# A change to a kernel

A Trainium2 kernel in Tile for eight cores. Each change is traced through the code before it is run; then its result is given, and at the end why.

## The inputs

From the reference program:

~~~python
D_MODEL = 2048
BATCH = 1
SEQ = 256
DEPTH = 2
CTX_LEN = 256
GRID_W = 64
W_A = 1024
HEAD_DIM = 64
N_HEADS = W_A // HEAD_DIM
W_B = 1024
POOL_WINDOWS = (2, 4, 8, 16)
N_POOL_GROUPS = len(POOL_WINDOWS)
POOL_GROUP_W = W_B // N_POOL_GROUPS
R_DECAY = 64
R_ICLR = 64
R_VRES = 32
NORM_EPS = 1e-6
GN_EPS = HEAD_DIM * 1e-5
OFF_RKV = 0
OFF_POOL = OFF_RKV + 3 * W_A
OFF_GATE_A = OFF_POOL + W_B
OFF_GATE_B = OFF_GATE_A + W_A
OFF_DECAY = OFF_GATE_B + W_B
OFF_ICLR = OFF_DECAY + 2 * R_DECAY
OFF_MERGE = OFF_ICLR + 2 * R_ICLR
IN_WIDTH = OFF_MERGE + 2 * D_MODEL
kernel_name = 'hybrid_bi_rwkv7_multipool_prefix_dit'
~~~

The reference program's inputs, by name, type and shape, before any split over the cores:

~~~text
x: bfloat16 [1, 256, 2048]
c: bfloat16 [1, 2048]
ctx: bfloat16 [1, 256, 2048]
c_ctx: bfloat16 [2048]
ada_w: bfloat16 [2, 2048, 6144]
ada_b: bfloat16 [2, 6144]
norm_g: bfloat16 [2, 2048]
w_in: bfloat16 [2, 2048, 10496]
tok_mu: bfloat16 [2, 3, 1024]
decay_w0: bfloat16 [2, 2, 1024]
decay_lora_b: bfloat16 [2, 2, 64, 1024]
iclr_a0: bfloat16 [2, 2, 1024]
iclr_lora_b: bfloat16 [2, 2, 64, 1024]
key_k: bfloat16 [2, 1024]
key_a: bfloat16 [2, 2, 1024]
bonus_rk: bfloat16 [2, 2, 16, 64]
gn_w: bfloat16 [2, 1024]
gn_b: bfloat16 [2, 1024]
vres_v0: bfloat16 [1, 1024]
vres_lora_a: bfloat16 [1, 2048, 32]
vres_lora_b: bfloat16 [1, 32, 1024]
pool_w: bfloat16 [2, 4, 256, 256]
pool_scale: bfloat16 [2, 1024]
w_out_a: bfloat16 [2, 1024, 2048]
w_out_b: bfloat16 [2, 1024, 2048]
w_out: bfloat16 [2, 2048, 2048]
final_g: bfloat16 [2048]
~~~

## The kernel

This version passes the check below.

~~~python
import math
from itertools import chain
import ml_dtypes
import numpy as np
import concourse.bass as bass
import concourse.tile as tile
from concourse import mybir
from concourse.kernels.custom_comms.mesh import tile_mesh_allgather_device
F32 = mybir.dt.float32
BF = mybir.dt.bfloat16
I32 = mybir.dt.int32
ALU = mybir.AluOpType
ACT = mybir.ActivationFunctionType
RG = [list(range(8))]
CSIG = math.exp(-0.5)
OFF_RKV, OFF_POOL, OFF_GA, OFF_GB, OFF_DEC, OFF_ICLR, OFF_MRG = 0, 3072, 4096, 5120, 6144, 6272, 6400
ALL8 = ("core_a", "core_b", "hbm")
CTX, LAT = 0, 1
def input_shard_spec():
    return {
        "ada_b": (None, None),
        "norm_g": (None, ALL8),
        "tok_mu": (None, None, ALL8),
        "decay_w0": (None, None, ALL8),
        "decay_lora_b": (None, None, None, ALL8),
        "iclr_a0": (None, None, ALL8),
        "iclr_lora_b": (None, None, None, ALL8),
        "key_k": (None, ALL8),
        "key_a": (None, None, ALL8),
        "bonus_rk": (None, None, ALL8, None),
        "gn_w": (None, ALL8),
        "gn_b": (None, ALL8),
        "vres_v0": (None, ALL8),
        "vres_lora_b": (None, None, ALL8),
        "pool_w": (None, ("core_a", "core_b"), None, "hbm"),
        "pool_scale": (None, ALL8),
        "w_out_a": (None, None, ALL8),
        "w_out_b": (None, None, ALL8),
        "w_out": (None, None, ALL8),
        "final_g": (ALL8,),
    }
def _tables():
    p = np.arange(128)[:, None] % 64
    f = np.arange(64)[None, :]
    eye = (p == f).astype(np.float32)
    m = [2.0 * (f < p), 2.0 * (f > p), f >= p, f <= p]
    for s in (1, 2, 4, 8, 16, 32):
        m.append(eye - 1.0 * ((p // (2 * s) == f // (2 * s)) & (p // s != f // s)))
    m.append(eye)
    masks = np.concatenate([np.asarray(a, np.float32) for a in m], axis=1)
    ident = np.eye(128, dtype=np.float32)
    blk = np.kron(np.eye(2), np.ones((64, 64))).astype(np.float32)
    ones = np.ones((128, 128), np.float32)
    blk2 = np.kron(np.eye(2), np.ones((64, 1))).astype(np.float32)
    cb = np.concatenate([masks, ident, blk, ones, blk2], axis=1).astype(ml_dtypes.bfloat16)
    pm = np.zeros((8, 256, 256), np.float32)
    for c in range(8):
        win = (2, 4, 8, 16)[c // 2]
        left = win // 2
        for t in range(256):
            lo, hi = max(t - left, 0), min(t + win - left, 256)
            pm[c, lo:hi, t] += 1.0 / (hi - lo)
            pm[c, t, t] -= 1.0
    pm = pm.reshape(8, 2, 128, 256).transpose(0, 2, 1, 3)
    return cb, np.ascontiguousarray(pm).astype(ml_dtypes.bfloat16)
def kernel(tc: tile.TileContext, ins: dict, outs: list) -> None:
    nc = tc.nc
    V, S, G, T = nc.vector, nc.scalar, nc.gpsimd, nc.tensor
    out = outs[0]
    pid = nc.sync.partition_id()
    vpid = nc.vector.partition_id()
    q4 = vpid // 2
    off_lat = nc.vector.snap(67 + (2 * (q4 % 2) - 1 - 65 * (q4 // 2) + 130 * (q4 // 3)))
    off_ctx = nc.vector.snap(1 + (2 * (vpid // 4) - 1))
    cbn, pmn = _tables()
    d_cb = nc.inline_tensor(cbn, name="tab_cb")
    d_pm = nc.inline_tensor(pmn, name="tab_pm")
    from contextlib import ExitStack
    es = ExitStack()
    with es:
        cp = es.enter_context(tc.sbuf_pool(name="const", bufs=1))
        wp = es.enter_context(tc.sbuf_pool(name="wts", bufs=1))
        xp = es.enter_context(tc.sbuf_pool(name="xn", bufs=1))
        sp = es.enter_context(tc.sbuf_pool(name="work", bufs=1))
        pmm = es.enter_context(tc.psum_pool(name="pmm", bufs=2))
        psc = es.enter_context(tc.psum_pool(name="psc", bufs=3))
        def tl(name, shape=(128, 256), dt=F32, tag=None, pool=None, bufs=None):
            kw = {} if bufs is None else {"bufs": bufs}
            return (pool or sp).tile(list(shape), dt, name=name, tag=tag or name, **kw)
        def ps1(name, shape, dt=F32):
            return psc.tile(list(shape), dt, name=name, tag="ps")
        def ps2(name, shape):
            return psc.tile(list(shape), F32, name=name, tag="ps2", bufs=1)
        def load(dst, src, eng=None):
            (eng or nc.sync).dma_start(out=dst, in_=src)
        cb = cp.tile([128, 11 * 64 + 386], BF, name="cb")
        load(cb[:, 704:1090], d_cb[:, 704:1090], nc.scalar)
        tdum = cp.tile([1, 2], F32, name="tdum")
        V.memset(tdum[:], 0.0)
        S.activation(tdum[:], tdum[:], ACT.Tanh)
        mk = [cb[:, 64 * i:64 * i + 64] for i in range(11)]
        Ls, Us, Ui, Li = mk[:4]
        lev = dict(zip((1, 2, 4, 8, 16, 32), mk[4:10]))
        id64 = mk[10]
        ident, blk, ones, blk2 = cb[:, 704:832], cb[:, 832:960], cb[:, 960:1088], cb[:, 1088:1090]
        hld = []
        for st in range(2):
            src = (ins["ctx"], ins["x"])[st]
            xo = tl(f"xo{st}", (128, 2, 256), BF)
            load(xo[:], src[0, :, bass.ds(pid * 256, 256)].rearrange("(t p) c -> p t c", p=128))
            hld.append(xo)
        ct = cp.tile([32, 128], BF, name="ct")
        load(ct[0:16, :], ins["c_ctx"].rearrange("(k p) -> k p", p=128))
        load(ct[16:32, :], ins["c"].rearrange("b (k p) -> (b k) p", p=128))
        adaw = {}
        def load_ada(l, js, gate=None):
            for j in js:
                w = wp.tile([128, 16, 256], BF, name="w8", tag="w8", bufs=5)
                if gate is not None:
                    V.tensor_copy(w[0:1, 0, 0:1], gate)
                load(w[:], ins["ada_w"][l, :, bass.ds(pid * 256 + j * 2048, 256)].rearrange("(k p) c -> p k c", p=128))
                adaw[l, j] = w
        load_ada(0, (1, 0))
        vts = [cp.tile([128, 128], BF, name=f"vt{i}") for i in range(2)]
        for i in range(2):
            V.memset(vts[i][:], 0.0)
        rows, nrow = {}, [0, 64]
        def vrow(name, n, src, i=1, eng=nc.gpsimd):
            load(vts[i][nrow[i] - 64 * i:nrow[i] - 64 * i + n, :], src, eng)
            rows[name] = nrow[i]
            nrow[i] += n
        for l in range(2):
            av = ins["ada_b"][l:l + 1, :].rearrange("l (j r q p) -> r (l j) q p", j=3, r=8, q=2, p=128)
            vrow(f"ab{l}", 6, av[bass.ds(pid, 1)].rearrange("o j q p -> (o j) q p"), 0, nc.sync)
        vrow("ng", 4, ins["norm_g"].rearrange("l (k p) -> (l k) p", p=128), 0, nc.scalar)
        vrow("w0", 4, ins["decay_w0"].rearrange("l j c -> (l j) c"))
        vrow("a0", 4, ins["iclr_a0"].rearrange("l j c -> (l j) c"))
        vrow("mu", 6, ins["tok_mu"].rearrange("l j c -> (l j) c"))
        vrow("kk", 2, ins["key_k"][:, :])
        vrow("ka", 4, ins["key_a"].rearrange("l j c -> (l j) c"))
        vrow("rk", 4, ins["bonus_rk"].rearrange("l j h c -> (l j) (h c)"))
        vrow("gw", 2, ins["gn_w"][:, :])
        vrow("gb", 2, ins["gn_b"][:, :])
        vrow("v0", 1, ins["vres_v0"][:, :])
        vrow("ps", 2, ins["pool_scale"][:, :])
        vrow("fg", 2, ins["final_g"].rearrange("(k p) -> k p", p=128))
        W = {}
        def load_w(l, name, src, n, gate=None):
            w = wp.tile([128, 16, n], BF, name=f"w{n}", tag="w8" if n == 256 else "w4", bufs=5 if n == 256 else 6)
            if gate is not None:
                V.tensor_copy(w[0:1, 0, 0:1], gate)
            load(w[:], src.rearrange("(k p) c -> p k c", p=128))
            W[l, name] = w
        lora = {}
        def load_lora(l):
            lw = tl("lorw", (128, 2, 128), BF, tag=f"lorw{l}")
            load(lw[:, 0, :], ins["decay_lora_b"][l].rearrange("d r c -> (d r) c"), nc.scalar)
            load(lw[:, 1, :], ins["iclr_lora_b"][l].rearrange("d r c -> (d r) c"), nc.scalar)
            lora[l] = lw
        def load_vl():
            wl = wp.tile([128, 16, 32], BF, name="wl", tag="wl", bufs=1)
            load(wl[:], ins["vres_lora_a"][0].rearrange("(k p) c -> p k c", p=128))
            lb = cp.tile([32, 128], BF, name="vlb")
            load(lb[:], ins["vres_lora_b"][0], nc.scalar)
            W[1, "vl"], W[1, "vlb"] = wl, lb
        def load_in(l, names, gate=None):
            wi = ins["w_in"]
            for nm in names:
                if nm == "dec":
                    load_w(l, nm, wi[l, :, OFF_DEC:OFF_DEC + 256], 256, gate)
                elif nm == "pool":
                    load_w(l, nm, wi[l, :, bass.ds((pid // 2) * 256 + OFF_POOL, 256)], 256, gate)
                    pw = tl("pwt", (128, 2, 128), BF, tag=f"pwt{l}")
                    load(pw[:], ins["pool_w"][l, 0].rearrange("(q p) o -> p q o", p=128), nc.scalar)
                    W[l, "pw"] = pw
                elif nm in ("m0", "m1"):
                    load_w(l, nm, wi[l, :, bass.ds(pid * 256 + (OFF_MRG + 2048 * int(nm[1])), 256)], 256, gate)
                else:
                    o = {"k": 1024, "v": 2048, "r": 0, "gb": OFF_GB, "ga": OFF_GA}[nm]
                    load_w(l, nm, wi[l, :, bass.ds(pid * 128 + o, 128)], 128, gate)
        def load_out(l, gate=None):
            woa = wp.tile([128, 2, 8, 256], BF, name="woa", tag="woa", bufs=1)
            wof = wp.tile([128, 16, 256], BF, name="wof", tag="wof", bufs=1)
            if gate is not None:
                V.tensor_copy(woa[0:1, 0, 0, 0:1], gate)
                V.tensor_copy(wof[0:1, 0, 0:1], gate)
            load(woa[:, 1], ins["w_out_b"][l].rearrange("(k p) c -> p k c", p=128))
            load(woa[:, 0], ins["w_out_a"][l].rearrange("(k p) c -> p k c", p=128))
            load(wof[:], ins["w_out"][l].rearrange("(k p) c -> p k c", p=128))
            W[l, "oa"], W[l, "of"] = woa, wof
        pmt = cp.tile([128, 2, 256], BF, name="pmt")
        h = []
        for st in range(2):
            hh = cp.tile([128, 2, 256], F32, name=f"h{st}")
            ph = ps1("ph", (128, 2, 2, 128), BF)
            for q in range(2):
                for t in range(2):
                    T.transpose(ph[:, q, t, :], hld[st][:, t, 128 * q:128 * q + 128], ident)
            V.tensor_copy(hh[:], ph[:].rearrange("p q t c -> p q (t c)"))
            h.append(hh)
        def sumsq(st, name):
            sqh = tl(f"sqh{st}", (128, 2, 256), BF, tag=f"gp_{st}")
            S.activation(sqh[:], h[st][:], ACT.Square)
            pq = pmm.tile([128, 2], F32, name="pssq", tag="po", bufs=1)
            for t in range(2):
                for q in range(2):
                    T.matmul(pq[:, t:t + 1], sqh[:, q, 128 * t:128 * t + 128], ones[:, 0:1], start=q == 0, stop=q == 1)
            return pq
        RT = 2048.0 ** 0.5
        vT = cp.tile([128, 128], F32, name="vT")
        vH = cp.tile([128, 128], F32, name="vH")
        omv = cp.tile([128, 128], F32, name="omv")
        omh = cp.tile([128, 128], F32, name="omh")
        v8 = cp.tile([128, 128], F32, name="v8")
        def vec_part(i):
            sl = slice(64 * i, 64 * i + 64)
            pt = ps1("pt", (128, 1024), BF)
            T.transpose(pt[:, 0:128], vts[i][:], ident)
            V.tensor_copy(vT[:, sl], pt[:, 0:64])
            if i:
                V.tensor_scalar(vH[:, sl], vT[:, sl], 0.5, None, ALU.mult)
                V.tensor_scalar(v8[:, sl], vT[:, sl], 8.0, None, ALU.mult)
                V.tensor_scalar(omv[:, sl], vT[:, sl], -1.0, 1.0, ALU.mult, ALU.add)
                V.tensor_scalar(omh[:, sl], vH[:, sl], -1.0, 1.0, ALU.mult, ALU.add)
        idf = cp.tile([128, 128], F32, name="idf")
        V.tensor_copy(idf[:], ident)
        smask = cp.tile([128, 256], F32, name="smask")
        V.memset(smask[:], 1.0)
        V.memset(smask[:].rearrange("p (c t) -> p c t", t=64)[:, :, 0:1], 0.0)
        pad = [[cp.tile([128, 464 if st else 260], F32, name=f"pad{st}{j}") for j in range(2)] for st in range(2)]
        def vc(name, i=0, src=None):
            src = vT if src is None else src
            return src[:, rows[name] + i:rows[name] + i + 1]
        mod = {}
        def ada(l, js):
            ps = pmm.tile([128, 2 * len(js), 4], F32, name="adaps", tag="po", bufs=1)
            for ji, j in enumerate(js):
                for q in range(2):
                    for kt in range(16):
                        T.matmul(ps[:, 2 * ji + q, :], adaw[l, j][:, kt, 128 * q:128 * q + 128], scT[:, kt, :],
                                 start=kt == 0, stop=kt == 15)
            for ji, j in enumerate(js):
                a = cp.tile([128, 2, 2], F32, name=f"ada{l}{j}")
                b = rows[f"ab{l}"] + 2 * j
                V.tensor_copy(a[:], ps[:, 2 * ji:2 * ji + 2, 0:2])
                V.tensor_tensor(a[:], a[:], ps[:, 2 * ji:2 * ji + 2, 2:4], ALU.add)
                V.tensor_tensor(a[:], a[:], vT[:, b:b + 2].unsqueeze(2).to_broadcast([128, 2, 2]), ALU.add)
                if j == 1:
                    g = rows["ng"] + 2 * l
                    V.tensor_scalar(a[:], a[:], 1.0, RT, ALU.add, ALU.mult)
                    V.tensor_tensor(a[:], a[:], vT[:, g:g + 2].unsqueeze(2).to_broadcast([128, 2, 2]), ALU.mult)
                if j == 2:
                    V.tensor_scalar(a[:], a[:], 0.25, None, ALU.mult)
                mod[l, j] = a
        def rsqrt(y, x, n, nm):
            i1 = tl("nwi" + nm, (128, 4), I32)
            V.tensor_scalar(i1[:, 0:n], x.bitcast(I32), 1, None, ALU.arith_shift_right)
            V.tensor_scalar(y.bitcast(I32), i1[:, 0:n], -1.0, float(0x5F1FFFF9), ALU.mult, ALU.add)
            t = tl("nwt" + nm, (128, 4))
            for a, b in ((0.703952253, 2.38924456), (0.5, 3.0)):
                V.tensor_tensor(t[:, 0:n], y, y, ALU.mult)
                V.scalar_tensor_tensor(t[:, 0:n], t[:, 0:n], -a, x, ALU.mult, ALU.mult)
                V.scalar_tensor_tensor(y, t[:, 0:n], a * b, y, ALU.add, ALU.mult)
        def rstd_of(allv, name, n=2):
            s4 = tl("s4" + name, (128, 4))
            V.tensor_reduce(s4[:, 0:n], allv.rearrange("p r t -> p t r"), mybir.AxisListType.X, ALU.add)
            y = tl("rst" + name, (128, 4))
            V.tensor_scalar(s4[:, 0:n], s4[:, 0:n], 2048e-6, None, ALU.add)
            rsqrt(y[:, 0:n], s4[:, 0:n], n, name)
            return y
        xg = {}
        def norm_apply(l, st, y):
            pr = pmm.tile([128, 256], F32, name="pr", tag="po", bufs=1)
            for t in range(2):
                T.matmul(pr[:, 128 * t:128 * t + 128], y[:, t:t + 1].to_broadcast([128, 128]), idf[:], start=True, stop=True)
            xo = tl(f"xo{st}", (128, 2, 256), BF)
            tmp = tl(f"xm{st}", (128, 2, 256), tag=f"sg_{st}")
            for q in range(2):
                V.tensor_tensor(tmp[:, q, :], h[st][:, q, :], pr[:], ALU.mult)
                S.activation(xo[:, q, :], tmp[:, q, :], ACT.Identity, scale=mod[l, 1][:, q, st:st + 1],
                             bias=mod[l, 0][:, q, st:st + 1])
            return xo
        def xg_tile(l, st):
            xg[l, st] = xp.tile([128, 8, 2, 256], BF, name=f"xg{st}", tag=f"xg{st}")
            return xg[l, st][:].rearrange("p r q t -> p r (q t)")
        def norm_send(l, st):
            yield 0, 0.6
            pq = sumsq(st, "n")
            yield 0.1, 5.0
            pay = tl(f"ssp{st}", (128, 2))
            V.tensor_copy(pay[:], pq[:])
            alls = tl(f"ssa{st}", (128, 8, 2))
            tile_mesh_allgather_device(tc, alls[:], pay[:], "R p f -> S p R f", replica_groups=RG)
            xo = norm_apply(l, st, rstd_of(alls[:], f"n{st}"))
            tile_mesh_allgather_device(tc, xg_tile(l, st), xo[:].rearrange("p q t -> p (q t)"),
                                       "R p f -> S p R f", replica_groups=RG)
            yield 0.9, 7.0
        def stats_both():
            pay = tl("sspb", (128, 4))
            for st in range(2):
                V.tensor_copy(pay[:, 2 * st:2 * st + 2], sumsq(st, "n")[:])
            alls = tl("ssab", (128, 8, 4))
            tile_mesh_allgather_device(tc, alls[:], pay[:], "R p f -> S p R f", replica_groups=RG)
            return pay, alls
        def norm_send_both(l, alls):
            y = rstd_of(alls[:], "nb", 4)
            xo = [norm_apply(l, st, y[:, 2 * st:2 * st + 2])[:].rearrange("p q t -> p (q t)") for st in range(2)]
            xa = [xg_tile(l, st) for st in range(2)]
            with tc.collective(replica_groups=RG, shared_outs=xa, sems=2) as cc:
                for st in range(2):
                    cc.remote_dma_broadcast_einops(xa[st], xo[st], remote_sem=cc.sems[st], repeat="R p f -> S p R f")
                for st in range(2):
                    cc.wait_inc(cc.sems[st], 16, acquire=[xa[st]])
        def mm(l, st, w, o=0, m=128):
            x = xg[l, st]
            ps = pmm.tile([128, 512], F32, name="mm", tag="mm")
            for kt in range(16):
                T.matmul(ps[0:m, 0:256], w[:, kt, o:o + m], x[:, kt // 2, kt % 2, :], start=kt == 0, stop=kt == 15)
            return ps[0:m, 0:256]
        def bcast_heads(rn, nm):
            rb = tl("rbh" + nm, (128, 4, 64))
            V.tensor_copy(rb[:], rn.unsqueeze(2).to_broadcast([128, 4, 64]))
            p = ps1("pbh", (128, 256))
            for t in range(2):
                T.matmul(p[:, 128 * t:128 * t + 128], rb[:, 2 * t:2 * t + 2, :].rearrange("p h c -> p (h c)"), idf[:],
                         start=True, stop=True)
            return p
        def head_sums(sq):
            p = ps1("phs", (128, 4))
            for t in range(2):
                T.matmul(p[:, 2 * t:2 * t + 2], sq[:, 128 * t:128 * t + 128], blk2, start=True, stop=True)
            return p
        vfirst = [cp.tile([128, 256], F32, name=f"vfirst{st}") for st in range(2)]
        S0 = [None, None]
        done = set()
        st_ = {}
        def c64(a):
            return a.rearrange("p (c t) -> p c t", t=64)
        def shifted(l, st, j, name, dt):
            z = f"_{st}"
            p = mm(l, st, W[l, name])
            pd = pad[st][j % 2]
            o = tl(name + z, dt=dt)
            bs = tl("shb" + z)
            if st == CTX:
                cen, sh, ov, bv, pv = pd[:, 1:257], pd[:, bass.ds(off_ctx, 256)], o[:], bs[:], p
            else:
                cen = pd[:, 67:67 + 264].rearrange("p (r w) -> p r w", w=66)[:, :, 0:64]
                sh = pd[:, bass.ds(off_lat, 264)].rearrange("p (r w) -> p r w", w=66)[:, :, 0:64]
                ov, bv, pv = c64(o[:]), c64(bs[:]), c64(p)
            S.copy(cen, pv)
            S.mul(bs[:], p, vc("mu", 3 * l + j, omv))
            V.scalar_tensor_tensor(ov, sh, vc("mu", 3 * l + j), bv, ALU.mult, ALU.add)
            return o
        def branch_a(l, st):
            emit = l == 0 or st == LAT
            z = f"_{st}"
            lw = lora[l]
            k = shifted(l, st, 1, "k", F32)
            k2 = tl("k2" + z, dt=BF)
            S.activation(k2[:], k[:], ACT.Square, scale=vc("kk", l))
            kb = tl("kb" + z, dt=BF)
            S.copy(kb[:], k[:])
            yield 2.1, 0
            dl = tl("dl" + z, dt=BF)
            S.activation(dl[:], mm(l, st, W[l, "dec"], 0), ACT.Tanh)
            yield 2.1, 0
            pa = mm(l, st, W[l, "dec"], 128)
            al = tl("al" + z, (128, 2, 256), BF)
            S.copy(al[:, 0, :], pa)
            V.tensor_tensor(al[:, 1, :], pa, al[:, 0, :], ALU.subtract)
            yield 2.1, 0
            n2 = tl("n2" + z, (128, 4))
            V.tensor_scalar(n2[:], head_sums(k2)[:], 1e-24, None, ALU.max)
            rn = tl("rn" + z, (128, 4))
            rsqrt(rn[:], n2[:], 4, "k" + z)
            vcn = l == 1
            if vcn:
                vl = tl("vl" + z, (32, 256), BF, tag="vl")
                S.copy(vl[:], mm(l, st, W[1, "vl"], 0, 32))
                yield 2.1, 0
            sg = tl("sg" + z, (128, 2, 256))
            tha = tl("tha" + z, (128, 2, 256), BF)
            cs = tl("cs" + z, (128, 2, 256))
            v = shifted(l, st, 2, "v", F32)
            yield 2.2, 0
            for d in range(2):
                dp = slice(64 * d, 64 * d + 64)
                pz = ps1("pz", (128, 512))
                T.matmul(pz[:, 0:256], lw[dp, 0, :], dl[dp, :], start=True, stop=True)
                for i in range(2):
                    T.matmul(pz[:, 256:512], lw[dp, 1, :], al[dp, i, :], start=i == 0, stop=i == 1)
                S.activation(sg[:, d, :], pz[:, 0:256], ACT.Tanh, scale=0.5, bias=vc("w0", 2 * l + d, vH))
                S.activation(tha[:, d, :], pz[:, 256:512], ACT.Tanh, scale=0.5, bias=vc("a0", 2 * l + d, vH))
            V.tensor_scalar(sg[:], sg[:], 1.0, None, ALU.add)
            V.tensor_tensor_scan(cs[:, 0, :], smask[:], sg[:, 0, :], 0.0, ALU.mult, ALU.add)
            V.tensor_tensor_scan(cs[:, 1, ::-1], smask[:], sg[:, 1, ::-1], 0.0, ALU.mult, ALU.add)
            kk = tl("kk" + z, dt=BF)
            pb = bcast_heads(rn[:], z)
            V.scalar_tensor_tensor(kk[:], k[:], vc("kk", l, vH), pb[:], ALU.mult, ALU.mult)
            gi = tl("gi" + z, (128, 2, 256), BF)
            S.activation(gi[:], cs[:], ACT.Exp, scale=0.5 * CSIG)
            gp = tl("gp" + z, (128, 2, 4, 66), BF)
            V.memset(gp[:, 0, :, 0:1], 1.0)
            V.memset(gp[:, 1, :, 64:65], 1.0)
            ge = tl("ge" + z, (128, 2, 2, 2))
            gv, gpv = [], []
            for d in range(2):
                cv_ = cs[:, d, :].rearrange("p (c t) -> p c t", t=64)
                S.activation(gp[:, d, :, 1 - d:65 - d], cv_, ACT.Exp, scale=-0.5 * CSIG)
                S.activation(ge[:, :, d, :], cv_[:, :, 63 if d == 0 else 0].rearrange("p (t s) -> p s t", s=2),
                             ACT.Exp, scale=-0.5 * CSIG)
                gv.append(gp[:, d, :, 1 - d:65 - d])
                gpv.append(gp[:, d, :, d:64 + d])
            yield 1.6, 0
            def bc2(a):
                return a[:].unsqueeze(1).to_broadcast([128, 2, 256])
            b_ = tl("b_" + z, (128, 2, 256), BF)
            V.tensor_scalar(b_[:], tha[:], 1.0, None, ALU.add)
            V.tensor_tensor(b_[:], b_[:], bc2(kk), ALU.mult)
            Xc = tl("Xc" + z, (128, 2, 256), BF)
            for d in range(2):
                V.tensor_tensor(c64(Xc[:, d, :]), c64(kk[:]), gpv[d], ALU.mult)
            Bc = tl("Bc" + z, (128, 2, 256), BF)
            V.tensor_tensor(Bc[:], b_[:], gi[:], ALU.mult)
            kd = tl("kd" + z, (128, 2, 256), BF)
            for d in range(2):
                V.tensor_scalar(kd[:, d, :], tha[:, d, :], vc("ka", 2 * l + d, vH), vc("ka", 2 * l + d, omh), ALU.mult, ALU.add)
            V.tensor_tensor(kd[:], kd[:], bc2(kb), ALU.mult)
            Kc = tl("Kc" + z, (128, 2, 256), BF)
            V.tensor_tensor(Kc[:], kd[:], gi[:], ALU.mult)
            if vcn:
                pz = ps1("pvz", (128, 256))
                T.matmul(pz[:], W[1, "vlb"][:], vl[:], start=True, stop=True)
                vg = tl("vg" + z, tag="Q" + z)
                S.activation(vg[:], pz[:], ACT.Tanh, scale=0.5, bias=vc("v0", 0, vH))
                dv = tl("dv" + z, tag="MTI" + z)
                V.tensor_tensor(dv[:], vfirst[st][:], v[:], ALU.subtract)
                V.scalar_tensor_tensor(dv[:], vg[:], 1.0, dv[:], ALU.add, ALU.mult)
                V.scalar_tensor_tensor(v[:], dv[:], 0.5, v[:], ALU.mult, ALU.add)
            else:
                S.copy(vfirst[st][:], v[:])
            vb = tl("vb" + z, dt=BF)
            S.copy(vb[:], v[:])
            Rc = r = None
            if emit:
                r = shifted(l, st, 0, "r", BF)
                yield 2.2, 0 if not vcn else 0.5
                Rc = tl("Rc" + z, (128, 2, 256), BF)
                for d in range(2):
                    V.tensor_tensor(c64(Rc[:, d, :]), c64(r[:]), gv[d], ALU.mult)
            else:
                yield 0.1, 2.0
            pv = ps1("pv", (128, 256))
            T.matmul(pv[:], blk, vb[:], start=True, stop=True)
            V.scalar_tensor_tensor(vb[:], pv[:], -1.0 / 64, v[:], ALU.mult, ALU.add)
            st_[l, st] = dict(Xc=Xc, Bc=Bc, Kc=Kc, Rc=Rc, vb=vb, v=v, r=r, kd=kd, ge=ge, emit=emit)
            yield 0.3, 1.0
        def blocks():
            for t in range(2):
                for h_ in range(2):
                    for s in range(2):
                        yield t, h_, s
        def hs(a, h_, c):
            return a[64 * h_:64 * h_ + 64, 64 * c:64 * c + 64]
        def chunk_scan(l, st):
            D = st_[l, st]
            emit, z = D["emit"], f"_{st}"
            Xc, Bc, Kc, Rc = D["Xc"], D["Bc"], D["Kc"], D["Rc"]
            def P(s):
                return slice(64 * s, 64 * s + 64)
            gua = tl("gua" + z, (128, 2560), BF)
            bkn = tl("bkn" + z, (128, 1024), F32)
            def gram(types, name):
                pg = ps2("pg", (128, 2, 4, 2, 64))
                o0 = {"GL": 0, "GU": 768, "AR": 1536}[name]
                o = gua[:, o0:o0 + 256 * len(types)].rearrange("p (h a t j) -> p h a t j", h=2, t=2, j=64)
                for i, (lt, rt, d, _) in enumerate(types):
                    for t, h_, s in blocks():
                        T.matmul(pg[P(s), h_, i, t, :], hs(lt[:, d, :], h_, 2 * t + s), hs(rt[:, d, :], h_, 2 * t + s),
                                 start=True, stop=True)
                i = 0
                while i < len(types):
                    n = i
                    while n < len(types) and types[n][3] is types[i][3]:
                        n += 1
                    V.tensor_tensor(o[:, :, i:n].rearrange("p h a t j -> p h (a t) j"),
                                    pg[:, :, i:n].rearrange("p h a t j -> p h (a t) j"),
                                    types[i][3].unsqueeze(1).unsqueeze(1).to_broadcast([128, 2, 2 * (n - i), 64]), ALU.mult)
                    i = n
                return o
            GL = gram([(Xc, Bc, 0, Ls), (Bc, Xc, 1, Ls), (Kc, Xc, 1, Ls)], "GL")
            yield 1.2, 0.7
            GU = gram([(Bc, Xc, 0, Us), (Xc, Bc, 1, Us), (Kc, Xc, 0, Us)], "GU")
            AkT = [GU[:, :, 2], GL[:, :, 2]]
            for g in (GL, GU):
                V.tensor_tensor(g[:, :, 0:2].rearrange("p h a t j -> p h (a t) j"),
                                g[:, :, 0:2].rearrange("p h a t j -> p h (a t) j"),
                                id64.unsqueeze(1).unsqueeze(1).to_broadcast([128, 2, 4, 64]), ALU.add)
            M = [GL[:, :, 0], GU[:, :, 1]]
            MT = [GU[:, :, 0], GL[:, :, 1]]
            yield 1.2, 0.0
            Vt = tl("Vt" + z, (128, 2, 2, 64), BF)
            pq = ps1("pq", (128, 8, 128), BF)
            for t in range(2):
                T.transpose(pq[:, t, :], D["vb"][:, 128 * t:128 * t + 128], ident)
            for d in range(2):
                for t in range(2):
                    T.transpose(pq[:, 2 + 2 * d + t, :], Xc[:, d, 128 * t:128 * t + 128], ident)
            S.copy(Vt[:], pq[:, 0:2].rearrange("p t (h c) -> p t h c", h=2))
            XP = tl("XP" + z, (128, 2, 2, 2, 128), BF, tag="sg" + z)
            for d in range(2):
                S.mul(XP[:, d, :, :, 0:64], pq[:, 2 + 2 * d:4 + 2 * d].rearrange("p t (h c) -> p h t c", h=2), 2.0)
            BK = bkn[:, 0:512].bitcast(BF).rearrange("p (a d t h c) -> p a d t h c", a=2, d=2, t=2, h=2)
            pq2 = ps1("pq2", (128, 8, 128), BF)
            for i, a in enumerate((Bc, Kc)):
                for d in range(2):
                    for t in range(2):
                        T.transpose(pq2[:, 4 * i + 2 * d + t, :], a[:, d, 128 * t:128 * t + 128], ident)
            S.copy(bkn[:, 0:512].bitcast(BF), pq2[:].rearrange("p a c -> p (a c)"))
            yield 0.8, 0.7
            pP = ps1("pP", (128, 2, 2, 2, 64))
            for d in range(2):
                for t, h_, s in blocks():
                    T.matmul(pP[P(s), d, h_, t, :], AkT[d][P(s), h_, t, :], Vt[P(s), t, h_, :], start=True, stop=True)
            S.copy(XP[:].rearrange("p d h t c -> p (d h t) c")[:, :, 64:128], pP[:].rearrange("p d h t c -> p (d h t) c"))
            def b4(m):
                return m.unsqueeze(1).unsqueeze(1).to_broadcast([128, 2, 2, 64])
            X, XT = [], []
            for d in range(2):
                a = tl(f"X{d}" + z, (128, 2, 2, 64), BF)
                b = tl(f"XT{d}" + z, (128, 2, 2, 64), BF)
                V.tensor_tensor(a[:], M[d], b4(lev[1]), ALU.mult)
                V.tensor_tensor(b[:], MT[d], b4(lev[1]), ALU.mult)
                X.append(a), XT.append(b)
            yield 0.6, 0.2
            if emit:
                AR = gram([(Bc, Rc, 0, Ui), (Kc, Rc, 0, Ui), (Bc, Rc, 1, Li), (Kc, Rc, 1, Li)], "AR")
                yield 1.4, 0.0
            for sz in (2, 4, 8, 16, 32):
                t1s = []
                for d in range(2):
                    p1 = ps1("p1", (128, 2, 2, 64))
                    for t, h_, s in blocks():
                        T.matmul(p1[P(s), h_, t, :], MT[d][P(s), h_, t, :], X[d][P(s), h_, t, :], start=True, stop=True)
                    t1 = tl(f"t1{d}" + z, (128, 2, 2, 64), BF)
                    V.tensor_tensor(t1[:], p1[:], b4(lev[sz]), ALU.mult)
                    t1s.append(t1)
                yield 0.75, 0.5
                for d in range(2):
                    t1 = t1s[d]
                    p2 = ps1("p2", (128, 2, 2, 2, 64))
                    for t, h_, s in blocks():
                        T.matmul(p2[P(s), 0, h_, t, :], t1[P(s), h_, t, :], XT[d][P(s), h_, t, :], start=True, stop=True)
                    if sz != 32:
                        for t, h_, s in blocks():
                            T.matmul(p2[P(s), 1, h_, t, :], XT[d][P(s), h_, t, :], t1[P(s), h_, t, :], start=True, stop=True)
                        S.copy(X[d][:], p2[:, 1])
                    S.copy(XT[d][:], p2[:, 0])
                yield 1.2 if sz != 32 else 0.75, 0.7
            WU = tl("WU" + z, (128, 2, 2, 2, 128), BF, tag="cs" + z)
            for d in range(2):
                pw = ps1("pw", (128, 2, 2, 128))
                for t, h_, s in blocks():
                    T.matmul(pw[P(s), h_, t, :], XT[d][P(s), h_, t, :], XP[P(s), d, h_, t, :], start=True, stop=True)
                S.mul(WU[:, d], pw[:], -1.0)
            yield 0.75, 0.8
            pT = ps2("pT", (128, 2, 2, 2, 2, 64))
            for d in range(2):
                for t, h_, s in blocks():
                    T.matmul(pT[P(h_), s, 0, d, t, :], WU[P(s), d, h_, t, 0:64], BK[P(s), 0, d, t, h_, :], start=True, stop=True)
                for t, h_, s in blocks():
                    o = pT[P(h_), s, 1, d, t, :]
                    T.matmul(o, BK[P(s), 1, d, t, h_, :], Vt[P(s), t, h_, :], start=True, stop=False)
                    T.matmul(o, BK[P(s), 0, d, t, h_, :], WU[P(s), d, h_, t, 64:128], start=False, stop=True)
            mti = tl("MTI" + z, (128, 2, 2, 2, 64), BF)
            def m4(a):
                return a.rearrange("p s d t c -> p s (d t) c")
            V.tensor_tensor(m4(mti[:]), m4(pT[:, :, 0]), id64.unsqueeze(1).unsqueeze(1).to_broadcast([128, 2, 4, 64]), ALU.add)
            n0 = bkn[:, 512:1024].rearrange("p (s d t c) -> p s d t c", s=2, d=2, t=2)
            V.tensor_tensor(m4(n0), m4(pT[:, :, 1]),
                            D["ge"][:].rearrange("p s d t -> p s (d t)").unsqueeze(3).to_broadcast([128, 2, 4, 64]), ALU.mult)
            order = [[0, 1, 2, 3], [3, 2, 1, 0]]
            if st == CTX:
                S0[CTX] = tl("S0_0", (128, 2, 4, 64), BF)
                S0[LAT] = tl("S0_1", (128, 2, 4, 64), BF)
                for d in range(2):
                    V.memset(S0[CTX][:, d, order[d][0], :], 0.0)
            for i in range(4 if st == CTX else 3):
                yield (1.2, 1.0) if i == 0 else (0.2, 0.6)
                if i == 0 and st == LAT:
                    yield "need", ("state", l)
                for d in range(2):
                    c = order[d][i]
                    t, s = c // 2, c % 2
                    dst = S0[st][:, d, order[d][i + 1], :] if i < 3 else S0[LAT][:, d, order[d][0], :]
                    if st == CTX and i == 0:
                        V.tensor_copy(dst, n0[:, s, d, t, :])
                        continue
                    pS = ps1("pS", (128, 64))
                    for h_ in range(2):
                        T.matmul(pS[P(h_), :], mti[P(h_), s, d, t, :], S0[st][P(h_), d, c, :], start=True, stop=True)
                    V.scalar_tensor_tensor(dst, pS[:], D["ge"][:, s, d, t:t + 1], n0[:, s, d, t, :], ALU.mult, ALU.add)
            if st == CTX:
                done.add(("state", l))
            if not emit:
                return
            yield 0.2, 0.3
            pQ = ps2("pQ", (128, 2, 2, 2, 2, 64))
            for d in range(2):
                for t, h_, s in blocks():
                    T.matmul(pQ[P(h_), s, 0, d, t, :], WU[P(s), d, h_, t, 0:64], AR[P(s), h_, 2 * d, t, :], start=True, stop=True)
            Q = tl("Q" + z, (128, 2, 2, 2, 64), BF)
            V.tensor_tensor(m4(Q[:]), m4(pQ[:, :, 0]),
                            Rc[:].rearrange("p d (t s j) -> p s (d t) j", s=2, j=64), ALU.add)
            yield 0.5, 0.5
            pY = ps2("pY", (128, 2, 4, 2, 64))
            for t, h_, s in blocks():
                o = pY[P(h_), s, 0, t, :]
                for d in range(2):
                    T.matmul(o, Vt[P(s), t, h_, :], AR[P(s), h_, 2 * d + 1, t, :], start=d == 0, stop=False)
                    T.matmul(o, WU[P(s), d, h_, t, 64:128], AR[P(s), h_, 2 * d, t, :], start=False, stop=d == 1)
            yield 0.6, 0.1
            pY2 = ps1("pY2", (128, 256))
            for t, h_, s in blocks():
                c = 2 * t + s
                for d in range(2):
                    T.matmul(hs(pY2, h_, c), S0[st][P(h_), d, c, :], Q[P(h_), s, d, t, :], start=d == 0, stop=d == 1)
            y = tl("y" + z)
            S.copy(y[:], pY2[:])
            yv = y[:].rearrange("p (t s j) -> p s t j", s=2, j=64)
            V.tensor_tensor(yv, pY[:, :, 0], yv, ALU.add)
            D["y"] = y
            yield 0.5, 1.4
        def gate(l, st, name, val, dst):
            z = f"_{st}"
            pg = mm(l, st, W[l, name])
            th = tl("gth" + z, tag=dst + z)
            S.activation(th[:], pg, ACT.Tanh, scale=0.5)
            V.scalar_tensor_tensor(th[:], th[:], 1.0, pg, ALU.add, ALU.mult)
            return th
        def pool_branch(l, st):
            z = f"_{st}"
            up = tl("up" + z, (128, 2, 256), BF, tag="tha" + z)
            for t in range(2):
                pp = pmm.tile([128, 512], F32, name="pp", tag="mm")
                for kt in range(16):
                    T.matmul(pp[:, 0:256], xg[l, st][:, kt // 2, kt % 2, 128 * t:128 * t + 128], W[l, "pool"][:, kt, :],
                             start=kt == 0, stop=kt == 15)
                S.copy(up[:, t, :], pp[:, 0:256])
                yield 2.1, 0.6 * t
            pld = tl("pld" + z, (128, 2, 256), BF, tag="gi" + z)
            pp = pmm.tile([128, 512], F32, name="pp2", tag="mm")
            for q in range(2):
                for j in range(2):
                    T.matmul(pp[:, 256 * q:256 * q + 256], up[:, j, 128 * q:128 * q + 128], pmt[:, j, :],
                             start=j == 0, stop=j == 1)
            S.copy(pld[:].rearrange("p q t -> p (q t)"), pp[:])
            yield 0.6, 0.8
            pp = pmm.tile([128, 512], F32, name="pp3", tag="mm")
            for q in range(2):
                T.matmul(pp[:, 0:256], W[l, "pw"][:, q, :], pld[:, q, :], start=q == 0, stop=q == 1)
            mx = tl("mx" + z, tag="b_" + z)
            S.mul(mx[:], pp[:, 0:256], vc("ps", l))
            yield 0.3, 0
            th = gate(l, st, "gb", None, "gp")
            gb = tl("gbm" + z, dt=BF, tag="k2" + z)
            V.tensor_tensor(gb[:], th[:], mx[:], ALU.mult)
            allb = tl("allb" + z, (128, 8, 256), BF, tag="allb")
            tile_mesh_allgather_device(tc, allb[:], gb[:], "R p f -> S p R f", replica_groups=RG)
            st_[l, st]["allb"] = allb
            yield 2.1, 4.0
        def gate_a(l, st):
            st_[l, st]["thg"] = gate(l, st, "ga", None, "al")
            yield 2.1, 0.8
        def merge_gates(l, st):
            z = f"_{st}"
            thm = tl("thm" + z, (128, 4, 256), BF)
            for m in range(2):
                for q in range(2):
                    S.activation(thm[:, 2 * m + q, :], mm(l, st, W[l, f"m{m}"], 128 * q), ACT.Tanh, scale=0.5)
                    yield 2.1, 0
            st_[l, st]["thm"] = thm
        def bonus(l, st):
            D, z = st_[l, st], f"_{st}"
            kd, r, v, thg = D["kd"], D["r"], D["v"], D["thg"]
            bq = tl("bq" + z, tag="Xc" + z)
            V.tensor_scalar(bq[:], kd[:, 0, :], vc("rk", 2 * l), None, ALU.mult)
            V.scalar_tensor_tensor(bq[:], kd[:, 1, :], vc("rk", 2 * l + 1), bq[:], ALU.mult, ALU.add)
            V.tensor_tensor(bq[:], bq[:], r[:], ALU.mult)
            bqb = tl("bqb" + z, (128, 2, 256), BF, tag="k" + z)
            S.copy(bqb[:, 0, :], bq[:])
            V.tensor_tensor(bqb[:, 1, :], bq[:], bqb[:, 0, :], ALU.subtract)
            yield 0, 2.0
            pb = ps1("pb", (128, 256))
            for i in range(2):
                T.matmul(pb[:], blk, bqb[:, i, :], start=i == 0, stop=i == 1)
            V.tensor_tensor(bq[:], pb[:], v[:], ALU.mult)
            V.scalar_tensor_tensor(bq[:], bq[:], vc("gb", l), thg[:], ALU.add, ALU.mult)
            tgw = tl("tgw" + z, tag="b_" + z)
            S.mul(tgw[:], thg[:], vc("gw", l, v8))
            D["bq"], D["tgw"] = bq, tgw
            yield 0.3, 0
        def group_norm(l, st):
            D, z = st_[l, st], f"_{st}"
            y = D["y"]
            y2 = tl("y2" + z, dt=BF, tag="kb" + z)
            S.activation(y2[:], y[:], ACT.Square)
            yield 0, 0.8
            V.tensor_tensor(y[:], y[:], D["tgw"][:], ALU.mult)
            va = tl("va" + z, (128, 4))
            V.tensor_scalar(va[:], head_sums(y2)[:], 64 * 64e-5, None, ALU.add)
            yield 0.1, 2.4
            rv = tl("rv" + z, (128, 4))
            rsqrt(rv[:], va[:], 4, "g" + z)
            pbh = bcast_heads(rv[:], z)
            yield 0.6, 0
            V.tensor_tensor(y[:], y[:], pbh[:], ALU.mult)
            ga = tl("gam" + z, dt=BF, tag="dl" + z)
            V.tensor_tensor(ga[:], y[:], D["bq"][:], ALU.add)
            alla = tl("alla" + z, (128, 8, 256), BF, tag="bkn" + z)
            tile_mesh_allgather_device(tc, alla[:], ga[:], "R p f -> S p R f", replica_groups=RG)
            D["alla"] = alla
            yield 0, 5.0
        def out_proj(l, st):
            D, z = st_[l, st], f"_{st}"
            woa, thm = W[l, "oa"], D["thm"]
            mg = tl("mg" + z, (128, 2, 256), BF, tag="MTI" + z)
            mbs = []
            for q in range(2):
                pp = pmm.tile([128, 512], F32, name="pab", tag="po", bufs=1)
                for kt in range(8):
                    T.matmul(pp[:, 0:256], woa[:, 1, kt, 128 * q:128 * q + 128], D["allb"][:, kt, :], start=kt == 0, stop=kt == 7)
                mb = tl(f"mb{q}" + z, tag=("k", "shb")[q] + z)
                V.scalar_tensor_tensor(mb[:], thm[:, 2 + q, :], 1.0, pp[:, 0:256], ALU.add, ALU.mult)
                mbs.append(mb)
                yield 1.05, 0.5
            for q in range(2):
                pp = pmm.tile([128, 512], F32, name="paa", tag="po", bufs=1)
                for kt in range(8):
                    T.matmul(pp[:, 0:256], woa[:, 0, kt, 128 * q:128 * q + 128], D["alla"][:, kt, :], start=kt == 0, stop=kt == 7)
                ma = tl("ma" + z, tag="y" + z)
                V.scalar_tensor_tensor(ma[:], thm[:, q, :], 1.0, pp[:, 0:256], ALU.add, ALU.mult)
                V.tensor_tensor(mg[:, q, :], ma[:], mbs[q][:], ALU.add)
                yield 1.05, 0.5 if q == 0 else 6.0
            allm = xp.tile([128, 8, 2, 256], BF, name="allm", tag=f"xg{st}")
            tile_mesh_allgather_device(tc, allm[:].rearrange("p r q t -> p r (q t)"), mg[:].rearrange("p q t -> p (q t)"),
                                       "R p f -> S p R f", replica_groups=RG)
            for q in range(2):
                pp = pmm.tile([128, 512], F32, name="po", tag="po", bufs=1)
                for kt in range(16):
                    T.matmul(pp[:, 0:256], W[l, "of"][:, kt, 128 * q:128 * q + 128], allm[:, kt // 2, kt % 2, :],
                             start=kt == 0, stop=kt == 15)
                V.scalar_tensor_tensor(h[st][:, q, :], pp[:, 0:256], mod[l, 2][:, q, st:st + 1], h[st][:, q, :],
                                       ALU.mult, ALU.add)
                yield 2.1, 0.5
        def need(*keys):
            for k in keys:
                yield "need", k
        def flag(key):
            done.add(key)
            yield 0, 0
        def act(f):
            f()
            yield 0, 0
        def schedule(*threads):
            live = [[g, 0.0, None] for g in threads]
            clock = 0.0
            while live:
                for t in live:
                    if t[2] in done:
                        t[2] = None
                can = [t for t in live if t[2] is None]
                assert can, [t[2] for t in live]
                now = [t for t in can if t[1] <= clock]
                t = now[0] if now else min(can, key=lambda t: t[1])
                try:
                    cost, lat = next(t[0])
                except StopIteration:
                    live.remove(t)
                    continue
                if cost == "need":
                    t[2] = lat
                    continue
                clock = max(clock, t[1]) + cost
                t[1] = clock + lat
        def warm(src, n):
            p = pmm.tile([128, 512], F32, name="warm", tag="mm")
            for _ in range(n):
                T.matmul(p[:, 0:256], ones, src, start=True, stop=True)
        pay, alls = stats_both()
        cth = cp.tile([32, 128], F32, name="cth")
        S.activation(cth[:], ct[:], ACT.Tanh, scale=0.5)
        V.scalar_tensor_tensor(cth[:], cth[:], 1.0, ct[:], ALU.add, ALU.mult)
        chl = cp.tile([32, 2, 128], BF, name="chl")
        V.tensor_scalar(cth[:], cth[:], 0.5, None, ALU.mult)
        V.tensor_copy(chl[:, 0, :], cth[:])
        V.tensor_tensor(chl[:, 1, :], cth[:], chl[:, 0, :], ALU.subtract)
        pt2 = ps1("pt2", (128, 1024), BF)
        for i in range(2):
            T.transpose(pt2[:, 32 * i:32 * i + 32], chl[:, i, :], ident[0:32, 0:32])
        scT = cp.tile([128, 16, 4], BF, name="scT")
        V.tensor_copy(scT[:].rearrange("p k s -> p s k"), pt2[:, 0:64].rearrange("p (s k) -> p s k", k=16))
        vec_part(0)
        load_in(0, ("dec", "k"), pay[0:1, 0:1])
        load(cb[:, 0:704], d_cb[:, 0:704], nc.scalar)
        load_lora(0)
        ada(0, (1, 0))
        norm_send_both(0, alls)
        for st in range(2):
            for j in range(2):
                G.memset(pad[st][j][:], 0.0)
        vec_part(1)
        gc, gl = xg[0, CTX][0:1, 0, 0, 0:1], xg[0, LAT][0:1, 0, 0, 0:1]
        load_in(0, ("v", "r"), gc)
        load_ada(0, (2,), gl)
        load_in(0, ("ga", "pool", "gb", "m0", "m1"), gl)
        load(pmt[:], d_pm[bass.ds(pid, 1)].rearrange("o p j t -> (o p) j t"))
        load_out(0, gl)
        def lz(f, *a):
            yield from f(*a)
        def do(f, *a):
            return act(lambda: f(*a))
        def tail(l, st, *extra):
            return chain(lz(gate_a, l, st), lz(bonus, l, st), lz(group_norm, l, st), *extra, need(("merge", l, st)),
                         lz(out_proj, l, st), flag(("out", l, st)))
        def side(l, st):
            return chain(lz(pool_branch, l, st), lz(merge_gates, l, st), flag(("merge", l, st)))
        with tc.manual_schedule(engines={mybir.EngineType.PE, mybir.EngineType.Pool}):
            schedule(
                chain(lz(branch_a, 0, CTX), flag("a0c"), lz(chunk_scan, 0, CTX),
                      tail(0, CTX, need("a0l"), do(ada, 1, (1, 0)), do(load_in, 1, ("dec", "pool"))),
                      lz(norm_send, 1, CTX), lz(branch_a, 1, CTX), lz(chunk_scan, 1, CTX)),
                chain(need("a0c"), lz(branch_a, 0, LAT), do(load_ada, 1, (1,)), do(load_lora, 1), do(load_vl),
                      do(load_in, 1, ("k", "v", "r", "gb")), do(ada, 0, (2,)), do(load_ada, 1, (0,)), flag("a0l"),
                      need(("merge", 0, CTX)), lz(chunk_scan, 0, LAT),
                      tail(0, LAT, do(load_in, 1, ("ga",)), need(("merge", 0, LAT)), do(load_in, 1, ("m0", "m1")),
                           do(load_ada, 1, (2,))),
                      do(load_out, 1), lz(norm_send, 1, LAT), lz(branch_a, 1, LAT), flag("a1l"),
                      lz(chunk_scan, 1, LAT), tail(1, LAT, do(ada, 1, (2,)))),
                chain(need("a0l"), lz(side, 0, CTX), lz(side, 0, LAT), need("a1l"), lz(side, 1, LAT)),
            )
        st = LAT
        pq = sumsq(st, "f")
        pay = tl("sspf", (128, 2))
        V.tensor_copy(pay[:], pq[:])
        hg = tl("hg", (128, 2, 256), BF, tag="xo1")
        for q in range(2):
            V.tensor_scalar(hg[:, q, :], h[st][:, q, :], vc("fg", q), RT, ALU.mult, ALU.mult)
        alls = tl("ssaf", (128, 8, 2))
        fin = tl("fin", (128, 2, 256), BF, tag="gp_0")
        finall = xp.tile([128, 2, 8, 256], BF, name="finall", tag="xg0")
        pf = ps1("pf", (128, 2, 2, 128), BF)
        for t in range(2):
            for q in range(2):
                T.transpose(pf[:, t, q, :], hg[:, q, 128 * t:128 * t + 128], ident)
            S.copy(fin[:, t, :], pf[:, t].rearrange("p q c -> p (q c)"))
        with tc.collective(replica_groups=RG, shared_outs=[alls[:], finall[:, 0], finall[:, 1]], sems=3) as cc:
            for i, (o, m) in enumerate(((alls[:], pay[:]), (finall[:, 0], fin[:, 0, :]), (finall[:, 1], fin[:, 1, :]))):
                cc.remote_dma_broadcast_einops(o, m, remote_sem=cc.sems[i], repeat="R p f -> S p R f")
            for i, o in enumerate((alls[:], finall[:, 0], finall[:, 1])):
                cc.wait_inc(cc.sems[i], 16, acquire=[o])
        y = rstd_of(alls[:], "f", 2)
        for t in range(2):
            ot = tl("ot", (128, 8, 256), BF, tag=f"gua_{t}")
            V.tensor_scalar(ot[:], finall[:, t], y[:, t:t + 1], None, ALU.mult)
            load(out[0, 128 * t:128 * t + 128, :].rearrange("t (r c) -> t r c", r=8), ot[:], (nc.sync, nc.scalar)[t])
~~~

## The check

Each version is built for the chip and then run in the instruction-level simulator with its race detector on. The run must end, and the outputs must be finite and agree with the reference within bounds. A version can fail by a data race, a semaphore race, a deadlock, NaN or inf, wrong values, a read of memory that it has not written, or a refusal by the build. The simulator fills memory that was never written with NaN and refuses most reads of bytes that still belong to an earlier tile. Tile gives a tile its slot at its first write; tiles of one tag take their slots in the order in which the code first writes them, while other ready work may be reordered; a deadlock over slots is found when the kernel is built.

## Change 1, to the kernel above

~~~diff
--- before.py
+++ after.py
@@ -666,10 +666,13 @@
             th = gate(l, st, "gb", None, "gp")
             gb = tl("gbm" + z, dt=BF, tag="k2" + z)
             V.tensor_tensor(gb[:], th[:], mx[:], ALU.mult)
+            yield 2.1, 0.8
+            if (l, st) == (0, LAT):
+                yield "need", "outb"
             allb = tl("allb" + z, (128, 8, 256), BF, tag="allb")
             tile_mesh_allgather_device(tc, allb[:], gb[:], "R p f -> S p R f", replica_groups=RG)
             st_[l, st]["allb"] = allb
-            yield 2.1, 4.0
+            yield 0, 0
         def gate_a(l, st):
             st_[l, st]["thg"] = gate(l, st, "ga", None, "al")
             yield 2.1, 0.8
@@ -734,6 +737,8 @@
                 mb = tl(f"mb{q}" + z, tag=("k", "shb")[q] + z)
                 V.scalar_tensor_tensor(mb[:], thm[:, 2 + q, :], 1.0, pp[:, 0:256], ALU.add, ALU.mult)
                 mbs.append(mb)
+                if q == 1:
+                    done.add("outb")
                 yield 1.05, 0.5
             for q in range(2):
                 pp = pmm.tile([128, 512], F32, name="paa", tag="po", bufs=1)
@@ -822,11 +827,12 @@
         def do(f, *a):
             return act(lambda: f(*a))
         def tail(l, st, *extra):
-            return chain(lz(gate_a, l, st), lz(bonus, l, st), lz(group_norm, l, st), *extra, need(("merge", l, st)),
+            return chain(need(("bonus", l, st)), lz(group_norm, l, st), *extra, need(("merge", l, st)),
                          lz(out_proj, l, st), flag(("out", l, st)))
         def side(l, st):
-            return chain(lz(pool_branch, l, st), lz(merge_gates, l, st), flag(("merge", l, st)))
-        with tc.manual_schedule(engines={mybir.EngineType.PE, mybir.EngineType.Pool}):
+            return chain(lz(gate_a, l, st), lz(bonus, l, st), flag(("bonus", l, st)), lz(pool_branch, l, st),
+                         lz(merge_gates, l, st), flag(("merge", l, st)))
+        with tc.manual_schedule(engines={mybir.EngineType.PE, mybir.EngineType.Pool, mybir.EngineType.DVE, mybir.EngineType.Activation}):
             schedule(
                 chain(lz(branch_a, 0, CTX), flag("a0c"), lz(chunk_scan, 0, CTX),
                       tail(0, CTX, need("a0l"), do(ada, 1, (1, 0)), do(load_in, 1, ("dec", "pool"))),
~~~

### Trace

1. The diff, hunk by hunk.
   - `pool_branch`: after the `gb` multiply, adds `yield 2.1, 0.8` and, for `(0, LAT)`, `yield "need", "outb"`. It touches the start of `allb` (tag "allb", one slot).
   - `out_proj`: adds `done.add("outb")` after the second `mb`. It touches only the `done` set.
   - `tail`: drops `gate_a` and `bonus` and waits on `("bonus", l, st)`.
   - `side`: runs `gate_a`, `bonus` and the flag, then `pool_branch` and `merge_gates`. Moved buffers are `gth` (tag al), `bq` (tag Xc), `bqb` (tag k) and `tgw` (tag b_), plus PSUM tags "mm" and "ps".
   - `manual_schedule`: adds DVE and Activation to PE and Pool, so the written order now holds on four engines.

2. Does the "outb" wait close a cycle between the Python threads? `side(0, LAT)` stops at it. The key is set in `out_proj(0, CTX)`, which waits on `("merge", 0, CTX)` and, through the tail, on `("bonus", 0, CTX)` and "a0l". `side(0, CTX)` precedes `side(0, LAT)` in the same chain, so both flags exist without "outb". `tail(0, LAT)` needs `("bonus", 0, LAT)`, which is set before the LAT pool branch reaches the wait. `side(1, LAT)` passes the `if` untouched. The assertion `assert can` is not met through this key.

3. Is `allb` safe? For `(0, LAT)` the gather is now written after the CTX matmuls on `D["allb"]`, both q groups, since `done.add` follows the second group. The single slot is then handed over in program order. `st_[0, LAT]["allb"]` is set before `("merge", 0, LAT)`, which `out_proj` awaits. This place closes.

4. Are the names read by the moved `bonus` present? `kd, r, v` come from `st_[l, st]`, written at the end of `branch_a`. "a0l" follows `branch_a(0, LAT)`, which itself follows "a0c"; "a1l" follows `branch_a(1, LAT)`. `thg` is set by `gate_a` just before. The weights "ga" for layer 1 are loaded by `do(load_in, 1, ("ga",))` in the LAT tail of layer 0, before "a1l". All names exist.

5. Tag lifetimes of the moved tiles. `bqb` takes k's slot: `k` is last read in `branch_a`, so nothing later holds it. `gth` takes al's slot, whose reads are also in `branch_a`. `bq` takes Xc's slot: `Xc` is read by `gram` GL, `gram` GU and the `pq` transposes, the first three segments of `chunk_scan`. Whether those come first depends on the schedule, counted next.

6. Tag b_: the tiles are `b_` (128x2x256 bf16, 1024 bytes), `tgw` and `mx` (128x256 fp32, 1024 bytes each). `sp` has `bufs=1` and `tl` passes no bufs, so there is one slot per z. `tgw` is written by `S.mul(tgw[:], thg[:], ...)` in `bonus`, and last read by `V.tensor_tensor(y[:], y[:], D["tgw"][:], ALU.mult)` in `group_norm`. `mx` is written by `S.mul(mx[:], pp[:, 0:256], vc("ps", l))` in `pool_branch`. In the old text `tgw` followed `chunk_scan`, and `mx` was read by the `gb` multiply within its own branch. Now `tgw` always precedes `mx`. Can `mx` come before the `group_norm` read?

7. Running `schedule` by hand, with clock 0 at "a0c". Thread 0 (CTX scan) has priority, thread 1 is `branch_a(0, LAT)`, and thread 2 waits on "a0l".
   - GL ends 1.2, ready 1.9; LAT k ends 3.3; GU 4.5; the Vt/BK segment 5.3, ready 6.0; LAT dec 7.4; pP 8.0, ready 8.2; LAT al 10.1; AR 11.5.
   - sz=2: t1 12.25, LAT v 14.45, p2 15.65, LAT gates 17.25. sz=4: t1 18.0, LAT r 20.2, p2 21.4, LAT last segment 21.7.
   - sz=8 t1: starts at 22.1, ends 22.85. Thread 1 then passes its zero-cost steps, sets "a0l" and blocks on `("merge", 0, CTX)`.
   - Thread 2: `gate_a` ends 24.95. sz=8 p2 ends 26.15; `bonus` first part costs 0, ready 28.15. sz=16 t1 ends 27.6, p2 29.3. `bonus` second part, writing `tgw`, ends 29.6. `up` t=0 ends 31.7.
   - sz=32 t1 32.45; `up` t=1 34.55; sz=32 p2 35.3; `pld` 35.9, ready 36.7. The WU segment starts at 36.0 and ends 36.75, ready 37.55.
   - Thread 2 is ready at 36.7, so the `pp3` matmuls and the write of `mx` are emitted here.

   So Xc's three reading segments precede `bq`, and step 5 closes. But `mx` is emitted while the CTX scan has only reached WU.

8. What remains of the CTX scan after that point? The `pT` segment, four state steps, `pQ`, `pY`, and `pY2` with `S.copy(y[:], pY2[:])`. After these, `tail` enters `group_norm`: `S.activation(y2[:], y[:], ACT.Square)`, then the DVE multiply with `tgw`.

9. Follow the engines at the emitted `mx`.
   - The ACT write of `mx` needs b_'s only slot, held by `tgw` until all its accessors finish, the DVE multiply in `group_norm` among them.
   - That multiply reads `y`, which comes from `S.copy(y[:], pY2[:])` on ACT.
   - ACT is in the manual set now, so that copy stands behind `mx` on ACT.

   The cycle is `mx` (ACT) -> `tgw` read (DVE) -> `S.copy` of `y` (ACT) -> `mx`. Since `manual_schedule` holds ACT to the written order, a blocked `mx` holds back everything written behind it on ACT in that region.

10. Could the order of step 7 be a near miss? `mx` trails `bonus` by three pool segments (2.1, 2.1 and 0.6 of cost). Twelve segments of thread 0 were still unrun when `bonus` ended, from sz=32 t1 through `pY2`, so a small error in a clock value does not put `group_norm` first. No thread key makes `pool_branch` wait for `group_norm`. Later, `("merge", 0, CTX)` is needed by `out_proj` alone, so nothing pulls the tail ahead.

11. Could the slot be freed without the read? `D["tgw"]` is the same tile object, and its release counts every accessor, so the slot cannot pass to `mx` before the multiply. A stale read is therefore excluded, and the wait cannot end.

12. Remaining places. The engine additions change order only; no new operand, shape or PSUM bank arises. `bq` likewise lives until `ga`, but no tile tagged Xc is written before `branch_a(1, CTX)`, which follows `out_proj(0, CTX)`. `group_norm`'s `y2` (tag kb) and `ga` (tag dl) meet no new holder.

13. Weighing: the key logic, `allb` and the names hold. The b_ slot is fatal on this fixed order, since `mx` must wait for a multiply whose input is produced later on the same engine. It is met in the first layer, for CTX, while the kernel is being built. The forecast is a slot deadlock.

Verdict before the run: it deadlocks (chance of passing: 4 in 100).

### Result

The version deadlocked.

~~~text
concourse.bass_interp.DeadlockException: Deadlock detected!
Tile w256_1998 (needed by I-1999, InstDMACopy from kernel.py::95) is waiting for a slot of tag 'w8' of pool 'wts' (bufs=5); all of that tag's slots are held by w256_369, w256_377, w256_380, w8_1040, w8_1095.
Tile woa_3283 (needed by I-3285, InstDMACopy from kernel.py::95) is waiting for a slot of tag 'woa' (without tag= or offset=, a tile's tag is its name) of pool 'wts' (bufs=1); all of that tag's slots are held by woa_384.
Tile wof_3284 (needed by I-3287, InstDMACopy from kernel.py::95) is waiting for a slot of tag 'wof' (without tag= or offset=, a tile's tag is its name) of pool 'wts' (bufs=1); all of that tag's slots are held by wof_385.
Tile mx_0_1339 (needed by I-1340, InstActivation from kernel.py::664) is waiting for a slot of tag 'b__0' of pool 'work' (bufs=1); all of that tag's slots are held by tgw_0_1227.
Tile mm_1427 (needed by I-1428, InstMatmult from kernel.py::318) is waiting for a slot of tag 'mm' (without tag= or offset=, a tile's tag is its name) of pool 'pmm' (bufs=2); all of that tag's slots are held by mm_1341, pp3_1336.
If the tiles on a line above must be live at the same time, raise bufs= for their tag or give some of them another tag.
Core 0, ins I-1359, InstActivation from kernel.py::639 deadlocked waiting for instruction I-1340, InstActivation from kernel.py::664 to start in instruction I-1359
Core 0, ins I-1360, InstTensorScalarPtr from kernel.py::640 deadlocked waiting for instruction I-1359, InstActivation from kernel.py::639 to complete in instruction I-1360
Core 0, ins I-1362, InstTensorTensor from kernel.py::668 deadlocked waiting for instruction I-1360, InstTensorScalarPtr from kernel.py::640 to complete in instruction I-1362
Core 0, ins I-1362, InstTensorTensor from kernel.py::668 deadlocked waiting for instruction I-1340, InstActivation from kernel.py::664 to complete in instruction I-1362
[cut]
~~~

## Trying a fix

Step 9 found it: `mx_0_1339` lacks slot `b__0`, held by `tgw_0_1227`; line 639's I-1359 waits behind I-1340. `kd` is dead after `bonus`, so `mx` takes it. The same slip awaits tag `ps2`: the new order writes LAT `GU` between CTX `pY` and `pY2`.

~~~diff
--- before.py
+++ after.py
@@ -621,5 +621,4 @@
                     T.matmul(o, Vt[P(s), t, h_, :], AR[P(s), h_, 2 * d + 1, t, :], start=d == 0, stop=False)
                     T.matmul(o, WU[P(s), d, h_, t, 64:128], AR[P(s), h_, 2 * d, t, :], start=False, stop=d == 1)
-            yield 0.6, 0.1
             pY2 = ps1("pY2", (128, 256))
             for t, h_, s in blocks():
@@ -632,5 +631,5 @@
             V.tensor_tensor(yv, pY[:, :, 0], yv, ALU.add)
             D["y"] = y
-            yield 0.5, 1.4
+            yield 1.1, 1.4
         def gate(l, st, name, val, dst):
             z = f"_{st}"
@@ -661,5 +660,5 @@
             for q in range(2):
                 T.matmul(pp[:, 0:256], W[l, "pw"][:, q, :], pld[:, q, :], start=q == 0, stop=q == 1)
-            mx = tl("mx" + z, tag="b_" + z)
+            mx = tl("mx" + z, tag="kd" + z)
             S.mul(mx[:], pp[:, 0:256], vc("ps", l))
             yield 0.3, 0
~~~

`kd` and `mx` both take 1024 bytes, and `bonus` precedes `pool_branch` in each `side`, so no space is added. Without the yield, no gram can claim the one `ps2` slot before `pY` is read. Recounted, `pssq` is written at 90.25 and copied near 96, long before LAT `out_proj` wants `po`; Xc's LAT readers precede `bq`. The remaining risk is an error in the later clock count or in the four-engine order. Chance of passing: 80 in 100.

The patched version passed the check.

The run confirms that the three edits together pass the check. No run tested the `mx` tag or the removed yield alone, so the `ps2` fault rests on the recount. The patched version was not run on a chip. The patch cures the fault for the check and keeps all of change 1. It gives up the switch point between `pY` and `pY2`. `norm_send` still holds `pssq`, in the one `po` slot, across `yield 0.1, 5.0`; only the clock values protect it.

## Why change 1 failed

A one-slot tag may change hands only if the earlier tile's last read depends on nothing that stands, on an engine held to written order, behind the next tile's first write or behind work that waits for that write. This follows from `bufs=1`, from release after every accessor, and from the engines in `manual_schedule`.

Before the change `bonus` followed `chunk_scan`, so `y` was already written when `tgw` took the slot, and ACT and DVE were not held to written order.

By the recount, the same rule applies to the PSUM tag. `pY` is read only after the `pY2` matmuls, so a gram of the other scan, written between them on PE, would wait for a slot that those later matmuls must free. No run showed that fault.

On a chip. The build stops while the instructions are being ordered, so no program exists and nothing reaches a chip.

The trace in hindsight. The forecast was right. Steps 6 to 9 decided it. The clock values of step 7 recount correctly.

False steps:
- Step 5, "nothing later holds it": `mb` for q=0 takes tag k in `out_proj`, after `bonus`.
- Step 10, "Twelve segments": eleven remain after `bonus`: sz=32 t1 and p2, WU, `pT`, four state steps, `pQ`, `pY`, `pY2`.
- Step 10, "No thread key makes `pool_branch` wait for `group_norm`": "outb" makes the (0, LAT) one wait, past its own `mx`, for `out_proj(0, CTX)`, which follows `group_norm(0, CTX)`. For CTX the statement stands.
- Step 10, "needed by `out_proj` alone": `chunk_scan(0, LAT)` waits for `("merge", 0, CTX)` as well. This does not pull the tail ahead, so the conclusion holds.

Step 9 names the ACT link alone; the `gb` multiply adds one on DVE, and the matmul into `mm_1427`, which waits for a slot held by `pp3_1336`, adds one on PE. Step 12 passes over PSUM slots held across a yield: `pY` in `ps2` is one. The passing run of the patched version shows that "outb" and the `allb` handover build and pass the check.

To carry over. When a block moves to another thread and its engines come under manual order, list every tag it writes, and every one-slot tile, PSUM included, that stays live across a yield whose timing shifts: for each one-slot tag, check that the earlier tile's last read does not depend on work that stands, on an engine held to written order, behind the next tile's first write or behind anything that waits for that write.
